# A change to a kernel

A Trainium2 kernel in raw Bass. Each change is traced through the code before it is run; then its result is given, and at the end why.

## The inputs

From the reference program:

~~~python
D_MODEL = 1024
BATCH = 1
SEQ = 512
DEPTH = 1
CHUNK = 128
RET_HEADS = 4
RET_DK = 128
RET_DV = 256
RET_QK_W = RET_HEADS * RET_DK
RET_V_W = RET_HEADS * RET_DV
SGU_GROUPS = 4
SGU_W = 1024
SGU_GW = SGU_W // SGU_GROUPS
D_FF = 2816
CONV_W = 3
ROPE_BASE = 10000.0
EPS = 1e-6
IN_SPLITS = (RET_QK_W, RET_QK_W, RET_V_W, RET_V_W, SGU_W, SGU_W, D_MODEL, D_MODEL)
IN_W = sum(IN_SPLITS)
HEAD_DIM = 64
A_HEADS = 8
A_KV_HEADS = 2
IDX_HEADS = 8
IDX_DIM = 64
TOPK_MAX = 256
B_HEADS = 8
B_KV_HEADS = 2
WINDOW = 128
Q_BLOCK = 128
D_FF_2 = 4 * D_MODEL
ROPE_THETA = 10000.0
RMS_EPS = 1e-6
LN_EPS = 1e-6
A_Q = A_HEADS * HEAD_DIM
A_KV = A_KV_HEADS * HEAD_DIM
IDX_Q = IDX_HEADS * IDX_DIM
B_Q = B_HEADS * HEAD_DIM
B_KV = B_KV_HEADS * HEAD_DIM
SPLIT_SIZES = (A_Q, A_KV, A_KV, IDX_Q, IDX_DIM, IDX_HEADS, B_Q, B_KV, B_KV, D_MODEL, D_MODEL)
D_IN = sum(SPLIT_SIZES)
_drawn_inputs = setup_inputs
def setup_inputs(seed=0):
    out = dict(first_inputs(seed))
    for name, value in second_inputs(seed + 1).items():
        if name != "x":
            out[name + "_2"] = value
    return out
def setup_inputs(seed=0):
    import zlib
    import numpy as np
    out = dict(_drawn_inputs(seed))
    spreads = {}
    factors = {'sgu_ln_b': 3.733,
     'b_spatial': 4.121,
     'conv_b': 3.042,
     'attn_norm_w_2': 8.0,
     'idx_k_norm_w_2': 8.0,
     'idx_k_norm_b_2': 8.0,
     'sinks_2': 41.012,
     'mlp_norm_w_2': 4.093,
     'final_norm_w_2': 8.05}
    for name, (base, spread) in spreads.items():
        noise = np.random.default_rng([zlib.crc32(name.encode()), seed]).standard_normal(out[name].shape)
        drawn = base * np.exp(spread * noise) if base else spread * noise
        out[name] = __import__('jax').numpy.asarray(drawn.astype(out[name].dtype))
    for name, factor in factors.items():
        out[name] = (out[name] * factor).astype(out[name].dtype)
    return out
~~~

## The kernel

This version passes the check below. Parts that the changes do not touch are left out, as marked.

~~~python
import concourse.bass as bass
from concourse import mybir
from contextlib import ExitStack
P = 128
D = 1024
S = 512
NT = S // P
KT = D // P
RET_H, RET_DK, RET_DV = 4, 128, 256
SGU_G = 4
FF = 2816
FB = FF // P
FF2 = 4096
HD = 64
HEADS, KV_HEADS = 8, 2
TOPK = min(256, S // 4)
EPS = 1e-6
NEG = -1.0e30
LOWEST = -3.0e38
STRIP = (2 * NT - 1) * P
IN1_G = 2 * RET_H * RET_DK + RET_H * RET_DV
IN1_U = IN1_G + RET_H * RET_DV
IN1_SV = IN1_U + D
IN1_AR = IN1_SV + D
IN1_AS = IN1_AR + D
IN2_AK = 512
IN2_IQ2 = 1024
IN2_BQ = 1352
IN2_BK = 1864
IN2_GA = 2120
IN2_GB = 3144
IB_W = IN2_BQ - IN2_IQ2
PAIRS = 2 * NT * HEADS
TILE = [0, 1, 2, 3, 3, 2, 1, 0]
HEAD = [0, 4, 1, 5, 2, 6, 3, 7]
GA_IN = 7
GA_PARTS = 4 * (KT - GA_IN)
PARTS = [2 + 4 * n for n in range(GA_PARTS)] + [23 + n * 11 // 13 for n in range(13)] + [34, 34, 35]
A_T_AT = [2, 3, 4, 5, 6]
def part_of(n):
    if n < GA_PARTS:
        return 0, GA_IN + n // 4, n % 4, 4
    n -= GA_PARTS
    return 1, n // 2, n % 2, 2
def attention_steps():
    steps = []
    for p in range(PAIRS // 2 + 4):
        step = []
        for kind, back in (("logits", 0), ("probs_T", 2), ("values", 3)):
            if 0 <= p - back < PAIRS // 2:
                step += [(kind, 2 * (p - back)), (kind, 2 * (p - back) + 1)]
        if p > 4 and p % 4 == 1:
            step.append(("sums", p // 4 - 1))
        if p > 4 and p % 4 == 2:
            step.append(("out_T", p // 4 - 1))
        if p > 4 * NT + 4 and p % 4 == 3:
            step.append(("o_split", p // 4 - 1))
        step += [("a_T", n) for n, at in enumerate(A_T_AT) if at == p]
        step += [("part", n) for n, at in enumerate(PARTS) if at == p]
        steps.append(step)
    return steps
def in_order(rank):
    return [e for step in ATTENTION for e in sorted(step, key=rank)]
def has_ticket(kind, n):
    if kind == "part":
        return part_of(n)[2] == part_of(n)[3] - 1
    return kind not in ("values", "sums", "o_split")
ATTENTION = attention_steps()
EVENTS = [e for step in ATTENTION for e in step]
ACT_EVENTS = in_order(lambda e: 0 if e[0] in ("probs_T", "o_split") else 1)
DVE_EVENTS = in_order(lambda e: {"logits": 2 * (e[1] % 2), "probs_T": 1}.get(e[0], 3))
TICKETED = [e for e in EVENTS if has_ticket(*e)]
RETENTION = [("scores", 0), ("scores", 1), ("values", 0), ("scores", 2), ("values", 1),
             ("scores", 3), ("values", 2), ("values", 3)]
TICKETS = [("h1", 8), ("qkvg", 8), ("conv_cols", 1), ("spatial_T", 1), ("vg", 12), ("qk_T", 8), ("g_end", 4), ("ret", 24), ("sv", 8),
           ("u", 8), ("o_T", 8), ("mix", 8), ("a_ret", 8), ("y_ret", 8), ("a_sgu", 8), ("y_sgu", 8),
           ("out1", 8), ("h2", 8), ("up1", 2 * FB), ("down1", 8), ("h3", 8),
           ("kv_iq", 4), ("iq_ik", 4), ("b_q", 4), ("b_kv_0", 2), ("i_T", 5), ("b_kv_1", 2),
           ("index1", 8), ("g_b_0", 1), ("index2", 8), ("g_b_1", 1), ("index3", 8), ("g_b_2", 1), ("b_T", 5),
           ("g_b_3", 5), ("a_q", 4), ("g_a", GA_IN), ("attention", len(TICKETED)), ("y_a", 8),
           ("out2", 8), ("h4", 8),
           ("up2_0", 16), ("down2_0", 8), ("up2_1", 16), ("down2_1", 8)]
UNITS = [("qkvg", 12), ("sv", 4), ("u", 4), ("a_ret", 4), ("y_ret", 4), ("a_sgu", 4), ("y_sgu", 4),
         ("out1", 4), ("up1", FB), ("down1", FB // 2), ("kv_iq", 2), ("iq_ik", 2), ("b_q", 2),
         ("b_kv", 1), ("g_b", 4), ("a_q", 2), ("g_a", 4), ("y_b", 2), ("y_a", 2), ("out2", 4),
         ("up2_0", 8), ("down2_0", 8), ("up2_1", 8), ("down2_1", 8)]
def starts(parts):
    at, out = 0, {}
    for name, n in parts:
        out[name] = at
        at += n
    return out, at
T0, N_TICKETS = starts(TICKETS)
ROTATING, COLUMN_BANK, VALUES_BANK = 5, 5, 6
def banks():
    out, rotating = [], 0
    for t in range(N_TICKETS):
        n = t - T0["attention"]
        if not 0 <= n < len(TICKETED):
            out.append(t % 8)
        elif TICKETED[n][0] == "part":
            out.append(COLUMN_BANK)
        else:
            out.append(rotating % ROTATING)
            rotating += 1
    return out
BANK = banks()
TURN = [BANK[:t].count(BANK[t]) for t in range(N_TICKETS)]
U0, N_UNITS = starts(UNITS)
UNIT = 2048
GIVEN = [0, *range(U0["out1"], N_UNITS)]
JOINT = {phase: U0[phase] + n - 2 for phase, n in (("out1", 4), ("down1", FB // 2), ("out2", 4), ("down2_1", 8))}
NEXT = {"out1": "up1", "down1": "kv_iq", "out2": "up2_0"}
def slot_tables():
    slot, free = {u: u % 2 for u in range(N_UNITS)}, {u: u for u in range(N_UNITS)}
    for phase, u in JOINT.items():
        slot[u], slot[u + 1] = (phase, 0), u % 2
        free[u], free[u + 1] = u - 1, u
        if phase in NEXT:
            slot[u + 2], slot[u + 3] = (u + 1) % 2, (phase, 1)
            free[u + 2], free[u + 3], free[u + 4] = u + 1, u + 1, u + 3
    return slot, free
SLOT, FREE = slot_tables()
def raw_count(u):
    return 32 * (u // 2 + u % 2)
def hi_count(u):
    return sum((v in GIVEN) == (u in GIVEN) for v in range(u + 1))
def event(kind, n):
    return T0["attention"] + TICKETED.index((kind, n))
def column_ticket(which, c):
    return event("part", next(n for n in range(len(PARTS)) if part_of(n)[:2] == (which, c) and has_ticket("part", n)))
B_KV = [T0["b_kv_0"], T0["b_kv_0"] + 1, T0["b_kv_1"], T0["b_kv_1"] + 1]
G_B = [T0["g_b_0"], T0["g_b_1"], T0["g_b_2"]] + [T0["g_b_3"] + n for n in range(5)]
G_A = [T0["g_a"] + c for c in range(GA_IN)] + [column_ticket(0, c) for c in range(GA_IN, KT)]
Y_B = [column_ticket(1, c) for c in range(KT)]
OTB_AT = 40
HI_AT = {1: U0["y_b"], GA_PARTS + 1: U0["y_b"] + 1, GA_PARTS + 9: U0["y_a"]}
def completion_order():
    order = list(range(N_TICKETS))
    for phase, h in (("out1", "h2"), ("down1", "h3"), ("out2", "h4")):
        o, h, k = T0[phase], T0[h], T0["kv_iq"]
        after = [o, o + 1, o + 2, o + 3, o + 4, h, h + 1, o + 5, o + 6, h + 2, h + 3, o + 7]
        if phase == "down1":
            after += [k, h + 4, h + 5, k + 1, h + 6, h + 7, k + 2, k + 3]
        for n, t in enumerate(after):
            order[t] = o + n
    return order
ORDER = completion_order()
class Count:
    def __init__(self, engine, sem):
        self.engine, self.sem, self.n = engine, sem, 0
    def up(self, instruction):
        instruction.then_inc(self.sem, 1)
        self.n += 1
    def wait(self):
        if self.n:
            self.engine.wait_ge(self.sem, self.n)
    def take(self, n=1):
        self.n += n
        self.engine.wait_ge(self.sem, self.n)
def two_blocks(nc: bass.Bass, a, out: bass.AP):
    f32 = mybir.dt.float32
    f32r = mybir.dt.float32r
    ALU = mybir.AluOpType
    ACT = mybir.ActivationFunctionType
    ctx = ExitStack()
    with ctx:
        BASE = (nc.sbuf_base + 31) // 32 * 32
        KB = 1024
        def at(name, shape, offset, dt=f32):
            return nc.alloc_sbuf_tensor_at(name, shape, dt, offset=int(BASE + offset))
        x = at("x", [P, NT, D], 0)
        hT_hi = at("hT_hi", [P, KT, S], 16 * KB, f32r)
        hT_lo = at("hT_lo", [P, KT, S], 32 * KB, f32r)
        h_added = at("h_added", [P, KT, S], 16 * KB)
        h_rows = at("h_rows", [P, KT, S], 32 * KB)
        raw = at("raw", [P, 2, UNIT], 48 * KB)
        w_hi = at("w_hi", [P, 2, UNIT], 64 * KB, f32r)
        w_lo = at("w_lo", [P, 2, UNIT], 80 * KB, f32r)
        gain = at("gain", [P, 2, D], 96 * KB)
        mask = at("mask", [P, NT, S], 96 * KB)
        small0 = 104 * KB
        ident = at("ident", [P, P], small0)
        rope2 = at("rope2", [P, NT, 3, HD // 2], small0 + 512)
        band = at("band", [P, 2 * P], small0 + 2048)
        conv = at("conv", [P, 4, 2 * FB], small0 + 3072)
        cells = at("cells", [P, 208], small0 + 3776)
        A = small0 + 3776 + 832
        eps = cells[:, 0:1]
        rms = cells[:, 160:168]
        rstd = cells[:, 168:176]
        sq = cells[:, 4:8]
        sink = cells[:, 8:16]
        nsink = cells[:, 16:24]
        lg = cells[:, 24:32]
        nm = cells[:, 32:48].rearrange("p (t h) -> p t h", t=2)
        rs = cells[:, 48:64].rearrange("p (t h) -> p t h", t=2)
        ri = cells[:, 64:80].rearrange("p (t h) -> p t h", t=2)
        sink_e = cells[:, 80:96].rearrange("p (t h) -> p t h", t=2)
        zero = cells[:, 176:177]
        gm = [cells[:, 96 + 8 * n:104 + 8 * n] for n in range(8)]
        v = at("v", [P, NT, RET_H * RET_DV], A)
        silu_g = at("silu_g", [P, NT, D], A + 16 * KB)
        qk = at("qk", [P, 2, NT, S], A + 32 * KB)
        o = at("o", [P, NT, RET_H, RET_DV], A + 32 * KB)
        qT = at("qT", [P, RET_H, S], A + 48 * KB)
        kT = at("kT", [P, RET_H, S], A + 56 * KB)
        sT = at("sT", [P, 2, NT, S], A + 64 * KB)
        rope_t = at("rope_t", [P, 2, S], A + 64 * KB)
        decay = at("decay", [P, 3, STRIP], A + 80 * KB)
        o_stat = at("o_stat", [P, 88], A + int(92.5 * KB))
        sv_stat = at("sv_stat", [P, 72], A + 87 * KB)
# ... lines 213 to 262 left out
        relu = at("relu", [P, HEADS, S], B2 + 70 * KB)
        sig_a = at("sig_a", [P, KT, S], B2 + 70 * KB)
        m2_lo = at("m2_lo", [P, KT, S], B2 + 70 * KB, f32r)
        m2_hi = at("m2_hi", [P, KT, S], A, f32r)
# ... lines 267 to 279 left out
        def slot_of(u):
            s = SLOT[u]
            return (w_hi[:, s, :], w_lo[:, s, :]) if s in (0, 1) else [tile[:, :] for tile in spare[s]]
        ps = ctx.enter_context(nc.psum_tensor("ps", [P, 8, S], f32))
        def sem(name):
            return ctx.enter_context(nc.semaphore(name))
# ... lines 286 to 337 left out
        probs_made = sem("probs_made")
        sigmoids_made = sem("sigmoids_made")
        sinks_arg = sem("sinks_arg")
        sinks_exp = sem("sinks_exp")
# ... lines 342 to 350 left out
        def bank(t):
            return ps[:, BANK[t], :]
        def await_psum(engine, t, i=0):
            engine.wait_ge(psum_ready, i * 8 + (ORDER[t] + 1))
        def await_evacuated(engine, t, i=0):
            engine.wait_ge(evacuated[BANK[t]], i + (TURN[t] + 1))
        block = ctx.enter_context(nc.Block())
        @block.sync
        def _(sp):
            def load(u, src, k, i=0, per=0):
                if u >= 2 or per:
                    sp.wait_ge(unit_split, i * (2 * per) + 2 * (u - 1))
                if len(src.shape) == 4:
                    dst = raw[:, u % 2, :].rearrange("p (k h n) -> p k h n", k=k, h=2)
                    parts = [(dst[:, :, h, :], src[:, :, h, :]) for h in range(2)]
                else:
                    dst = raw[:, u % 2, 0:k * src.shape[2]].rearrange("p (k n) -> p k n", k=k)
                    parts = [(dst[:, h:h + k // 2, :], src[:, h:h + k // 2, :]) for h in (0, k // 2)]
                for h, (part, of) in enumerate(parts):
                    sp.dma_start(part, of).then_inc(raw_loaded[u % 2] if u or per else first_loaded[h], 16)
            def load_heads(u, src):
                sp.wait_ge(unit_split, 2 * (u - 1))
                dst = raw[:, u % 2, :].rearrange("p (k n) -> p k n", k=4)
                for g in range(KV_HEADS):
                    of = src[g * 4 * HD:(g + 1) * 4 * HD, :].rearrange("(k p) n -> p k n", p=HD)
                    sp.dma_start(dst[g * HD:(g + 1) * HD, :, :], of).then_inc(raw_loaded[u % 2], 16)
            def load_x(t):
                sp.dma_start(x[:, t, :], a["x"][0, t * P:(t + 1) * P, :]).then_inc(x_loaded[t], 16)
            load_x(0)
            load_x(1)
            def rows(name):
                return a[name].rearrange("(k p) n -> p k n", p=P)
            def wide(name, c, n=512):
                w = rows(name)
                return [w[:, h * 4:h * 4 + 4, c:c + n] for h in range(2)]
# ... lines 386 to 410 left out
            def narrow(phase, name, c, n=4):
                for j in range(n):
                    load(U0[phase] + j, rows(name)[:, :, c + j * 256:c + j * 256 + 256], KT)
# ... lines 414 to 418 left out
            def long(phase, name, n, row0=0):
                w = rows(name)
                with sp.Fori(0, n // 2) as i:
                    for j in range(2):
                        load(U0[phase] + j, w[:, bass.ds(i * 4 + (row0 + 2 * j), 2), :], 2, i, 2)
                if n % 2:
                    load(U0[phase] + n - 1, w[:, row0 + 2 * n - 2:row0 + 2 * n, :], 2)
# ... lines 426 to 432 left out
            def load_wide2(phase, c, n=512):
                for h, src in enumerate(wide("w_in2", c, n)):
                    load(U0[phase] + h, src, 4)
# ... lines 436 to 440 left out
            load_wide2("a_q", 0)
            narrow("g_a", "w_in2", IN2_GA)
            for phase, name in (("y_b", "w_branch_b"), ("y_a", "w_branch_a")):
                for j in range(2):
                    load_heads(U0[phase] + j, a[name][:, j * 512:j * 512 + 512])
# ... lines 446 to 476 left out
            def split_all(u, end):
                if u % 2:
                    split(u)
                    u += 1
                with pool.Fori(0, (end - u) // 2) as i:
                    for s in range(2):
                        split(u + s, i)
                if (end - u) % 2:
                    split(end - 1)
# ... lines 486 to 506 left out
        def _(pe):
            h_in = Count(pe, h_made)
            def claim(t, i=0):
                if TURN[t]:
                    pe.wait_ge(evacuated[BANK[t]], i + TURN[t])
            def three(dst, a_hi, a_lo, b_hi, b_lo, start, stop):
                first = nc.tensor.matmul(dst, a_hi, b_hi, start=start, stop=False)
                nc.tensor.matmul(dst, a_hi, b_lo, start=False, stop=False)
                return first, nc.tensor.matmul(dst, a_lo, b_hi, start=False, stop=stop)
            def weights(u, k, n, i=0, per=0, wait=True):
                if wait:
                    pe.wait_ge(unit_split, i * (2 * per) + 2 * (u + 1))
                pair = slot_of(u + per)
                return [w[:, 0:k * n].rearrange("p (k n) -> p k n", k=k) for w in pair]
            def first_two_T(u, t, phase):
                for half in range(2):
# ... lines 523 to 525 left out
                    for c in range(4):
# ... lines 527 to 532 left out
                        for kk in range(KT):
                            first, last = three(ps[:, BANK[t + c], tok], hi[:, kk, cc], lo[:, kk, cc],
                                                hT_hi[:, kk, tok], hT_lo[:, kk, tok], kk == 0, kk == KT - 1)
                            if half == 0 and c % 2 == 0 and kk == 0:
                                first.then_inc(unit_started, 1)
                        if half == 1:
                            last.then_inc(psum_ready, 1)
            def column(u, t, k, n, c, r_hi, r_lo, i=0, per=0, ready=None):
                hi, lo = weights(u, k, n, i, per, wait=c == 0)
                claim(t, i)
                for kk in range(k):
                    if ready:
                        ready(kk)
                    cc = slice(c * P, (c + 1) * P)
                    first, last = three(bank(t), hi[:, kk, cc], lo[:, kk, cc], r_hi[:, kk, :],
                                        r_lo[:, kk, :], kk == 0, kk == k - 1)
                    if c == 0 and kk == 0:
                        first.then_inc(unit_started, 1)
                last.then_inc(psum_ready, 1)
            def unit_T(u, t, k, n, r_hi, r_lo, i=0, per=0, ready=None):
                for c in range(n // P):
                    column(u, t + c, k, n, c, r_hi, r_lo, i, per, None if c else ready)
            def first_unit(t):
                h_transposes("h1", 0)
                hi, lo = weights(0, 4, 512, wait=False)
                for tt in range(NT):
# ... lines 559 to 561 left out
                    for kk in range(4):
                        if tt == 0 and kk % 2 == 0:
                            pe.wait_ge(unit_split, 1 + kk // 2)
                        first, last = three(bank(t + tt), hT_hi[:, kk, tok], hT_lo[:, kk, tok], hi[:, kk, :],
                                            lo[:, kk, :], kk == 0, False)
                        if tt == 0 and kk == 0:
# ... lines 568 to 570 left out
            def unit_N(u, t, k, n, k0, start, stop, i=0, per=0, tiles=range(NT)):
                for tt in tiles:
# ... lines 573 to 577 left out
                    for kk in range(k):
                        first, last = three(ps[:, BANK[t + tt], 0:n], hT_hi[:, k0 + kk, tok],
                                            hT_lo[:, k0 + kk, tok], hi[:, kk, :], lo[:, kk, :],
                                            start and kk == 0, stop and kk == k - 1)
                        if tt == 0 and kk == 0:
# ... lines 583 to 620 left out
            def long(phase, n, l_hi, l_lo, ready, after=None):
                for j in range(n - 2):
                    unit_L(U0[phase] + j, T0[phase], 2 * j, l_hi, l_lo, j == 0, False, ready)
                if phase in JOINT:
                    last_two_L(U0[phase] + n - 2, T0[phase], 2 * n - 4, l_hi, l_lo, ready, after)
                else:
                    for j in range(n - 2, n):
                        unit_L(U0[phase] + j, T0[phase], 2 * j, l_hi, l_lo, False, j == n - 1, ready)
            def transposes(t, blocks, width=P):
                claim(t)
                for n, src in enumerate(blocks):
                    k = src.shape[0]
                    last = nc.tensor.transpose(ps[:, BANK[t], n * width:n * width + width], src, ident[0:k, 0:k])
                last.then_inc(psum_ready, 1)
            def h_transposes(phase, tt):
                h_in.take()
                for half in range(2):
                    transposes(T0[phase] + 2 * tt + half,
                               [h_rows[:, 4 * half + n, tt * P:(tt + 1) * P] for n in range(4)])
            def warm(t, n):
                for _ in range(n):
                    nc.tensor.matmul(bank(t), idle[:, 0:P], idle[:, P:P + S], start=True, stop=True)
            def await_h(phase, tt):
                for half in range(2):
                    await_evacuated(pe, T0[phase] + 2 * tt + half)
            def narrow(phase, r_hi, r_lo, ready=None):
                for j in range(4):
                    unit_T(U0[phase] + j, T0[phase] + 2 * j, KT, 256, r_hi, r_lo, ready=ready if j == 0 else None)
            def wide(phase, n=512):
                for h in range(2):
                    unit_N(U0[phase] + h, T0[phase], 4, n, 4 * h, h == 0, h == 1)
            def table_transposes():
                pe.wait_ge(tables_loaded, 16 * 9)
                transposes(T0["conv_cols"], [conv_rows[:, n, :] for n in range(4)], 2 * FB)
                transposes(T0["spatial_T"], [spatial[:, g, :] for g in range(SGU_G)])
# ... lines 656 to 703 left out
            for b in range(2):
                for h in range(2):
                    unit_N(U0["sv"] + 2 * b + h, T0["sv"] + 4 * b, 4, 512, 4 * h, h == 0, h == 1)
            narrow("u", hT_hi, hT_lo)
            for tt in range(NT):
                pe.wait_ge(o_gated, tt + 1)
# ... lines 710 to 713 left out
            for c in range(KT):
# ... lines 715 to 719 left out
                last.then_inc(psum_ready, 1)
            narrow("a_ret", hT_hi, hT_lo)
            for tt in range(NT):
                await_h("o_T", tt)
            narrow("y_ret", oT_hi, oT_lo)
            narrow("a_sgu", hT_hi, hT_lo)
            narrow("y_sgu", yT_hi, yT_lo, ready=lambda k: pe.wait_ge(lo_made, k + 1))
            long("out1", 4, mT_hi, mT_lo, ready=lambda k: pe.wait_ge(lo_made, KT + k + 1), after="h2")
            t, u = T0["up1"], U0["up1"]
            first_two_T(u, t, "h2")
            for j in range(2, 4):
                unit_T(u + j, t + 2 * j, KT, 256, hT_hi, hT_lo)
            with pe.Fori(1, FB // 4) as i:
                for j in range(4):
                    unit_T(u + j, t + 2 * j, KT, 256, hT_hi, hT_lo, i, 4)
            for j in range(FB // 4 * 4, FB):
                unit_T(u + j, t + 2 * j, KT, 256, hT_hi, hT_lo)
            long("down1", FB // 2, f_hi, f_lo, ready=lambda k: pe.wait_ge(f_made, k + 1),
                 after="h3")
            def head_pairs(src, tt, t):
                transposes(t, [src[:, tt, r * P:(r + 1) * P] for r in range(4)])
            def await_tickets(base, n):
                for t in range(base, base + n):
                    await_evacuated(pe, t)
            def index_scores(tt):
                n = (tt + 1) * P
                for h in range(HEADS):
                    t = T0[f"index{tt}"] + h
                    claim(t)
                    r = slice(HD * (h % 2), HD * (h % 2) + HD)
                    nc.tensor.matmul(ps[:, BANK[t], 0:n], qT_a[r, h // 2, tt * P:(tt + 1) * P], kT_a[r, 0:n],
                                     start=True, stop=True).then_inc(psum_ready, 1)
            def gb_column(c):
                column(U0["g_b"] + c // 2, G_B[c], KT, 256, c % 2, hT_hi, hT_lo)
            both = []
            for tt in range(NT):
                await_h("h3", tt)
                if tt == 0:
                    both = [weights(U0["kv_iq"] + h, 4, 512) for h in range(2)]
                t = T0["kv_iq"] + tt
                claim(t)
                tok = slice(tt * P, (tt + 1) * P)
                for kk in range(KT):
                    hi, lo = both[kk // 4]
                    first, last = three(bank(t), hT_hi[:, kk, tok], hT_lo[:, kk, tok], hi[:, kk % 4, :],
                                        lo[:, kk % 4, :], kk == 0, kk == KT - 1)
                    if tt == 0 and kk % 4 == 0:
                        first.then_inc(unit_started, 1)
                last.then_inc(psum_ready, 1)
                if tt < 2:
                    h_transposes("h3", tt + 2)
            wide("iq_ik", IB_W)
            wide("b_q")
            unit_N(U0["b_kv"], B_KV[0], KT, 256, 0, True, True, tiles=range(2))
            for tt in range(NT):
                pe.wait_ge(i_rotated, 3 * tt + 3)
                transposes(T0["i_T"] + tt, [kn[:, tt, 256:384], kn[:, tt, 384:512], ib[:, tt, 0:P], ib[:, tt, P:2 * P]])
            transposes(T0["i_T"] + 4, [ik2[:, tt, :, :].rearrange("p a d -> p (a d)") for tt in range(NT)])
            unit_N(U0["b_kv"], B_KV[2] - 2, KT, 256, 0, True, True, tiles=range(2, NT))
            await_tickets(T0["i_T"], 5)
            index_scores(1)
            gb_column(0)
            index_scores(2)
            gb_column(1)
            index_scores(3)
            gb_column(2)
            for tt in range(NT):
                pe.wait_ge(b_rotated, 2 * tt + 2)
                head_pairs(qn, tt, T0["b_T"] + tt)
            transposes(T0["b_T"] + 4, [bkv[:, tt, 0:P] for tt in range(NT)])
            for c in range(3, KT):
                gb_column(c)
            wide("a_q")
            for j in range(GA_IN // 2):
                unit_T(U0["g_a"] + j, T0["g_a"] + 2 * j, KT, 256, hT_hi, hT_lo)
            column(U0["g_a"] + 3, G_A[6], KT, 256, 0, hT_hi, hT_lo)
            def column_part(n):
                which, c, part, parts = part_of(n)
                if which == 0:
                    u, t, k, width, cc, r_hi, r_lo = U0["g_a"] + c // 2, G_A[c], KT, 256, c % 2, hT_hi, hT_lo
                else:
                    u, t, k, width, cc, r_hi, r_lo = U0["y_b"] + c // 4, Y_B[c], 4, 512, c % 4, oTb_hi, oTb_lo
                if part == 0:
                    if which == 1 and c == 0:
                        pe.wait_ge(lo_made, 2 * KT + NT)
                    claim(t)
                hi, lo = weights(u, k, width, wait=part == 0 and cc == 0)
                col = slice(cc * P, (cc + 1) * P)
                for kk in range(k * part // parts, k * (part + 1) // parts):
                    first, last = three(bank(t), hi[:, kk, col], lo[:, kk, col], r_hi[:, kk, :], r_lo[:, kk, :],
                                        kk == 0, kk == k - 1)
                    if cc == 0 and kk == 0:
                        first.then_inc(unit_started, 1)
                if part == parts - 1:
                    last.then_inc(psum_ready, 1)
            def swa_value(kb, g):
                return bkv[:, kb, P + g * HD:P + (g + 1) * HD]
            def dsa_value(kb, g):
                return kn[:, kb, P + g * HD:P + (g + 1) * HD]
            await_tickets(T0["b_T"], 5)
            for kind, s in EVENTS:
                if kind == "part":
                    column_part(s)
                    continue
                if kind == "a_T":
                    t = event("a_T", s)
                    if s < NT:
                        pe.wait_ge(a_rotated, 2 * s + 2)
                        head_pairs(qn, s, t)
                    else:
                        transposes(t, [kn[:, tt, 0:P] for tt in range(NT)])
                    continue
                if kind == "out_T":
                    t = event("out_T", s)
                    pe.wait_ge(ri_made, s + 1)
                    transposes(t, [wide_ri[:, s % 2, n * P:(n + 1) * P] for n in range(4)])
                    continue
                if kind in ("sums", "o_split"):
                    continue
                turn, h = s // HEADS, HEAD[s % HEADS]
                branch, tt = turn // NT, TILE[turn]
                k0 = 0 if branch else max(tt - 1, 0)
                nk = tt + 1 - k0
                if kind == "logits":
                    t = event("logits", s)
                    q, k = (qT_a, kT_a) if branch else (qT_b, kT_b)
                    if branch and s == NT * HEADS:
                        for n in range(5):
                            await_evacuated(pe, event("a_T", n))
                    claim(t)
                    r = slice(HD * (h // 4), HD * (h // 4) + HD)
                    nc.tensor.matmul(ps[:, BANK[t], 0:nk * P], q[r, h % 4, tt * P:(tt + 1) * P],
                                     k[r, k0 * P:(tt + 1) * P], start=True, stop=True).then_inc(psum_ready, 1)
                elif kind == "probs_T":
                    pe.wait_ge(probs_made, s + 1)
                    transposes(event("probs_T", s), [probs[:, s % 4, n * P:(n + 1) * P] for n in range(nk)])
                elif s % 2 == 0:
                    value = dsa_value if branch else swa_value
                    b = VALUES_BANK + turn % 2
                    if s % HEADS == 0 and turn < 2:
                        await_evacuated(pe, max(t for t in range(T0["attention"]) if BANK[t] == b))
                    elif s % HEADS == 0:
                        pe.wait_ge(o_made, turn - 1)
                    for g in range(KV_HEADS):
                        await_evacuated(pe, event("probs_T", s + g))
                    col = slice(h % 4 * P, (h % 4 + 1) * P)
                    for n in range(nk):
                        for g in range(KV_HEADS):
                            last = nc.tensor.matmul(ps[g * HD:(g + 1) * HD, b, col], value(k0 + n, g),
                                                    probs_T[:, (s + g) % 4, n * P:(n + 1) * P],
                                                    start=n == 0, stop=n == nk - 1)
# ... lines 871 to 873 left out
            for j in range(2):
                unit_T(U0["y_a"] + j, T0["y_a"] + 4 * j, 4, 512, oTa_hi, oTa_lo)
            long("out2", 4, m2_hi, m2_lo, ready=lambda k: pe.wait_ge(lo_made, 2 * KT + NT + k + 1), after="h4")
            for half in range(2):
# ... lines 878 to 880 left out
                for j in range(2 if half == 0 else 0, 8):
                    unit_T(u + j, t + 2 * j, KT, 256, hT_hi, hT_lo)
                long(f"down2_{half}", 8, f2_hi, f2_lo,
                     ready=lambda k, half=half: pe.wait_ge(f2_made, 16 * half + k + 1))
        FIRST_ACT = [("B", 0), ("B", 1), ("W", 0), ("W", 1), ("C", 0), ("B", 2), ("B", 3), ("C", 1), ("C", 2), ("C", 3)]
        FIRST_DVE = [("B", 0), ("W", 0), ("C", 0), ("B", 1), ("B", 2), ("C", 1), ("B", 3), ("C", 2), ("C", 3)]
        STEPS = [("A", 0), ("B", 0), ("A", 1), ("C", 0), ("B", 1), ("A", 2), ("C", 1), ("B", 2),
                 ("A", 3), ("C", 2), ("B", 3), ("C", 3)]
        @block.scalar
        def _(act):
# ... lines 891 to 895 left out
            def evacuate(t, dst, func, src=None):
                await_psum(act, t)
                nc.scalar.activation(dst, bank(t) if src is None else src, func).then_inc(evacuated[BANK[t]], 1)
            def give_hi(u, i=0, per=0, started=False, n=UNIT):
                s = u % 2
                act.wait_ge(raw_loaded[s], i * (16 * per) + raw_count(u))
                if started:
                    act.wait_ge(unit_started, FREE[u])
                nc.scalar.activation(slot_of(u)[0][:, 0:n], raw[:, s, 0:n], ACT.Copy).then_inc(hi_given, 1)
            def load_gain(n, src):
                act.dma_start(gain[:, n, :], src.partition_broadcast(P)).then_inc(gains_loaded, 16)
            def boundary(kind, tin, tout):
                step.up(nc.scalar.activation(sq[:, 1:2], eps, ACT.Sqrt))
                for which, tt in FIRST_ACT if kind == "none" else STEPS:
# ... lines 910 to 950 left out
                    elif which == "C" and tout is not None:
                        for half in range(2):
                            t = tout + 2 * tt + half
                            await_psum(act, t)
                            hi_out.up(nc.scalar.activation(
                                hT_hi[:, 4 * half:4 * half + 4, tt * P:(tt + 1) * P],
                                bank(t).rearrange("p (k n) -> p k n", k=4), ACT.Copy))
            act.dma_start(gain[0:1, 0, :], a["g_pre_mix"][None, :]).then_inc(gains_loaded, 16)
# ... lines 959 to 963 left out
            def decay_exp(h):
                act.wait_ge(decay_arg, h + 1)
                nc.scalar.activation(decay[:, h % 2, :], decay[:, h % 2, :], ACT.Exp).then_inc(decay_made, 1)
# ... lines 967 to 1023 left out
            for c in range(KT):
                evacuate(T0["a_ret"] + c, mT[:, c, :], ACT.Sigmoid)
            for c in range(KT):
                evacuate(T0["a_sgu"] + c, sgu_gate[:, c, :], ACT.Sigmoid)
            for c in range(KT):
                if c in (5, 7):
                    give_hi(U0["out1"] + (c - 5) // 2, started=True)
                hot_in.take()
                hi_out.up(nc.scalar.activation(mT_hi[:, c, :], mT[:, c, :], ACT.Copy))
            for u in range(JOINT["out1"], U0["up1"] + 2):
                give_hi(u, started=True)
            boundary("norm", T0["out1"], T0["h2"])
            give_hi(U0["up1"] + 2, started=True)
            await_evacuated(act, T0["h2"] + 7)
            load_gain(0, a["g_post_ffn"])
            load_gain(1, a["attn_norm"])
            def up_unit(j, i=0):
# ... lines 1041 to 1049 left out
                if j or not isinstance(i, int):
                    give_hi(U0["up1"] + j + 2, i, 4)
                await_evacuated(act, t, i)
                nc.scalar.activation(taps[:, j % 2, 0, :], taps[:, j % 2, 0, :],
# ... lines 1054 to 1061 left out
                    up_unit(j, i)
            for j in range(FB // 4 * 4, FB):
                up_unit(j)
            for u in range(U0["down1"] + 2, U0["kv_iq"] + 2):
                give_hi(u, started=True)
            boundary("norm", T0["down1"], T0["h3"])
            for n, name in enumerate(("ik_norm_w", "ik_norm_b")):
                act.dma_start(ik_gain[:, n, :], a[name].partition_broadcast(P)).then_inc(ik_gain_loaded, 16)
            def evacuate_pairs(t, dst):
                evacuate(t, dst.rearrange("p (r g d) -> p g r d", r=4, g=2), ACT.Copy,
                         bank(t).rearrange("p (g r d) -> p g r d", g=2, r=4))
            def evacuate_T(base, dst):
                for tt in range(NT):
                    evacuate(base + tt, dst[:, :, tt * P:(tt + 1) * P], ACT.Copy,
                             bank(base + tt).rearrange("p (r n) -> p r n", r=4))
            def index_positive(tt):
                n = (tt + 1) * P
                for h in range(HEADS):
                    s = (tt - 1) * HEADS + h
                    t = T0[f"index{tt}"] + h
                    await_psum(act, t)
                    if s >= HEADS:
                        act.wait_ge(hot, 2 * KT + s - HEADS + 1)
                    nc.scalar.activation(relu[:, h, 0:n], ps[:, BANK[t], 0:n],
                                         ACT.Relu).then_inc(evacuated[BANK[t]], 1)
            def evacuate_bkv(tt):
                evacuate(B_KV[tt], bkv[:, tt, :], ACT.Copy, ps[:, BANK[B_KV[tt]], 0:2 * P])
            def gate_b(c):
                evacuate(G_B[c], sig_b[:, c, :], ACT.Sigmoid)
            give_hi(U0["iq_ik"], started=True, n=4 * IB_W)
            for tt in range(NT):
                evacuate(T0["kv_iq"] + tt, kn[:, tt, :], ACT.Copy)
            give_hi(U0["iq_ik"] + 1, started=True, n=4 * IB_W)
            give_hi(U0["b_q"], started=True)
            for tt in range(NT):
                t = T0["iq_ik"] + tt
                evacuate(t, ib[:, tt, :], ACT.Copy, ps[:, BANK[t], 0:IB_W])
            give_hi(U0["b_q"] + 1, started=True)
            act.wait_ge(ik_stats, NT)
            nc.scalar.activation(ik_stat[:, 40:44], ik_stat[:, 25:33:2], ACT.Sqrt, bias=eps).then_inc(ik_rms, 1)
            give_hi(U0["b_kv"], started=True)
            for tt in range(NT):
                evacuate_pairs(T0["b_q"] + tt, qn[:, tt, :])
            give_hi(U0["g_b"], started=True)
            evacuate_bkv(0)
            evacuate_bkv(1)
            evacuate_T(T0["i_T"], qT_a)
            evacuate(T0["i_T"] + 4, kT_a[:, :], ACT.Copy)
            evacuate_bkv(2)
            evacuate_bkv(3)
            index_positive(1)
            give_hi(U0["g_b"] + 1, started=True)
            gate_b(0)
            index_positive(2)
            gate_b(1)
            index_positive(3)
            give_hi(U0["g_b"] + 2, started=True)
            gate_b(2)
            evacuate_T(T0["b_T"], qT_b)
            evacuate(T0["b_T"] + 4, kT_b[:, :], ACT.Copy)
            gate_b(3)
            give_hi(U0["g_b"] + 3, started=True)
            gate_b(4)
            gate_b(5)
            give_hi(U0["a_q"], started=True)
            gate_b(6)
            gate_b(7)
            give_hi(U0["a_q"] + 1, started=True)
            give_hi(U0["g_a"], started=True)
            for tt in range(NT):
                evacuate_pairs(T0["a_q"] + tt, qn[:, tt, :])
            give_hi(U0["g_a"] + 1, started=True)
            act.wait_ge(hot, 2 * KT + (NT - 1) * HEADS)
            for c in range(GA_IN):
                evacuate(G_A[c], sig_a[:, c, :], ACT.Sigmoid)
                if c in (1, 3):
                    give_hi(U0["g_a"] + c // 2 + 2, started=True)
            for kind, s in ACT_EVENTS:
                if kind == "logits":
                    turn, h = s // HEADS, HEAD[s % HEADS]
                    nk = TILE[turn] + 1 if turn >= NT else min(TILE[turn] + 1, 2)
                    if s % HEADS == 0 and turn >= 2:
                        act.wait_ge(ri_made, turn - 1)
                    await_evacuated(act, event("logits", s))
                    nc.scalar.activation(probs[:, s % 4, 0:nk * P], probs[:, s % 4, 0:nk * P], ACT.Exp,
                                         bias=nm[:, turn % 2, h:h + 1], scale=-1.0,
                                         accum_out=rs[:, turn % 2, h:h + 1]).then_inc(probs_made, 1)
                    if s % HEADS == HEADS - 1 and turn < NT:
                        act.wait_ge(sinks_arg, turn + 1)
                        nc.scalar.activation(sink_e[:, turn % 2, :], sink_e[:, turn % 2, :],
                                             ACT.Exp).then_inc(sinks_exp, 1)
                    k = s - OTB_AT
                    if k == 0:
                        act.wait_ge(o_made, NT)
                    if 0 <= k < NT:
                        hi_out.up(nc.scalar.activation(oTb_hi[:, k, :], oTb[:, k, :], ACT.Copy))
                elif kind == "probs_T" and s % 2:
                    turn = s // HEADS
                    nk = TILE[turn] + 1 if turn >= NT else min(TILE[turn] + 1, 2)
                    t = event("probs_T", s)
                    if s >= 4:
                        act.wait_ge(values_made[1], s // 2 - 1)
                    evacuate(t, probs_T[:, s % 4, 0:nk * P], ACT.Copy, ps[:, BANK[t], 0:nk * P])
                elif kind == "out_T":
                    t = event("out_T", s)
                    if s:
                        act.wait_ge(o_made, s)
                    evacuate(t, ri_T[:, :], ACT.Copy)
                elif kind == "o_split":
                    tok = slice(TILE[s] * P, (TILE[s] + 1) * P)
                    act.wait_ge(o_made, s + 1)
                    hi_out.up(nc.scalar.activation(oTa_hi[:, :, tok], oTb[:, :, tok], ACT.Copy))
                elif kind == "a_T":
                    t = event("a_T", s)
                    if s < NT:
                        evacuate(t, qT_a[:, :, s * P:(s + 1) * P], ACT.Copy, bank(t).rearrange("p (r n) -> p r n", r=4))
                    else:
                        evacuate(t, kT_a[:, :], ACT.Copy)
                elif kind == "part":
                    which, c, part, parts = part_of(s)
                    if which == 0 and part == parts - 1:
                        evacuate(G_A[c], sig_a[:, c, :], ACT.Copy)
                    if s in HI_AT:
                        give_hi(HI_AT[s], started=True)
            nc.scalar.activation(sig_a[:, GA_IN:KT, :], sig_a[:, GA_IN:KT, :], ACT.Sigmoid).then_inc(sigmoids_made, 1)
            give_hi(U0["y_a"] + 1, started=True)
            await_evacuated(act, event("logits", PAIRS - 1))
            load_gain(0, a["mlp_norm"])
            load_gain(1, a["final_norm"])
            hot_in.n += (NT - 1) * HEADS
            for c in range(KT):
                if c == 4:
                    give_hi(U0["out2"], started=True)
                elif c == 7:
                    give_hi(U0["out2"] + 1, started=True)
                hot_in.take()
                hi_out.up(nc.scalar.activation(m2_hi[:, c, :], sig_a[:, c, :], ACT.Copy))
            for u in range(JOINT["out2"], U0["up2_0"] + 2):
                give_hi(u, started=True)
            boundary("plain", T0["out2"], T0["h4"])
            give_hi(U0["up2_0"] + 2, started=True)
            for half in range(2):
                for i in range(2):
                    for j in range(8):
                        t = T0[f"up2_{half}"] + j
                        await_evacuated(act, t, i)
                        nc.scalar.activation(f2_t[:, j % 4, :], f2_t[:, j % 4, :], ACT.Square).then_inc(squared, 1)
                        act.wait_ge(squared, i * 8 + (16 * half + j + 1))
                        nc.scalar.activation(f2_hi[:, bass.ds(i * 8 + j, 1), :], f2_t[:, j % 4:j % 4 + 1, :],
                                             ACT.Copy).then_inc(f2_hi_made, 1)
                        u = U0[f"up2_{half}"] + 4 * i + j // 2 + 2
                        if j % 2 and u != U0["up2_0"] + 2:
                            give_hi(u)
                after = U0["up2_1"] if half == 0 else N_UNITS
                for u in range(U0[f"down2_{half}"] + 2, min(after + 2, N_UNITS)):
                    give_hi(u, started=True)
            boundary("plain", T0["down2_1"], None)
            act.wait_ge(out_made, NT + 1)
            act.dma_start(out[0, S - P:S, D // 2:D], out_rows[:, NT - 1, D // 2:D]).then_inc(stored, 16)
        @block.vector
        def _(dve):
            step = Count(dve, dve_step)
            rms_in = Count(dve, rms_made)
            h_out = Count(dve, h_made)
            hi_in = Count(dve, hi_made)
            hot_out = Count(dve, hot)
            lo_out = Count(dve, lo_made)
            V = nc.vector
            def boundary(kind, tin, tout, post, pre):
                for which, tt in FIRST_DVE if kind == "none" else STEPS:
                    c = 2 * tt + (which == "B")
                    tok = slice(tt * P, (tt + 1) * P)
                    if which == "A" and kind == "norm":
                        rms_in.take()
                        step.up(V.reciprocal(rstd[:, c:c + 1], rms[:, c:c + 1]))
                        step.wait()
                        for half in range(2):
                            t = tin + 2 * tt + half
                            V.scalar_tensor_tensor(h_added[:, 4 * half:4 * half + 4, tok],
                                                   bank(t).rearrange("p (k n) -> p k n", k=4), rstd[:, c:c + 1],
                                                   gain[:, post, half * 512:half * 512 + 512].rearrange(
                                                       "p (k n) -> p k n", k=4),
                                                   ALU.mult, ALU.mult).then_inc(evacuated[BANK[t]], 1)
                        for half in range(2):
                            await_evacuated(dve, tin + 2 * tt + half)
                        row = x[:, tt, :].rearrange("p (k n) -> p k n", k=KT)
                        V.tensor_tensor(row, row, h_added[:, :, tok], ALU.add).then_inc(x_added, 1)
                    elif which == "A" and kind == "plain":
                        for half in range(2):
                            t = tin + 2 * tt + half
                            cc = slice(half * 512, half * 512 + 512)
                            await_psum(dve, t)
                            V.tensor_tensor(x[:, tt, cc], bank(t), x[:, tt, cc], ALU.add).then_inc(evacuated[BANK[t]], 1)
                            if tout is None and tt == NT - 1:
                                await_evacuated(dve, t)
                                step.up(V.tensor_tensor(out_rows[:, tt, cc], x[:, tt, cc], gain[:, pre, cc], ALU.mult))
                    elif which == "W":
                        dve.wait_ge(first_hi, 1)
                        half = slice(0, UNIT // 2)
                        V.tensor_tensor(w_lo[:, 0, half], raw[:, 0, half], w_hi[:, 0, half].bitcast(f32),
# ... lines 1262 to 1290 left out
                    elif which == "C" and tout is not None:
                        for half in range(2):
                            t = tout + 2 * tt + half
                            dst = (slice(None), slice(4 * half, 4 * half + 4), slice(tt * P, (tt + 1) * P))
                            hi_in.take()
                            V.tensor_tensor(hT_lo[dst], bank(t).rearrange("p (k n) -> p k n", k=4),
                                            hT_hi[dst].bitcast(f32), ALU.subtract).then_inc(evacuated[BANK[t]], 1)
            def low(u, n=UNIT):
                hi, lo = slot_of(u)
                dve.wait_ge(hi_given, hi_count(u))
                for c in (slice(0, n // 2), slice(n // 2, n)):
                    V.tensor_tensor(lo[:, c], raw[:, u % 2, c], hi[:, c].bitcast(f32),
                                    ALU.subtract).then_inc(unit_split, 1)
# ... lines 1304 to 1359 left out
            def decay_args(h):
                if h:
                    dve.wait_ge(decay_arg, h)
                step.up(V.tensor_scalar(decay[:, h % 2, :], distance[:, :], 0.0, lg[:, h:h + 1], ALU.max, ALU.mult))
                step.up(V.tensor_scalar(decay[:, 2, :], distance[:, :], 0.0, gm[0][:, 4 + h:5 + h], ALU.min, ALU.mult))
                step.wait()
                V.tensor_tensor(decay[:, h % 2, :], decay[:, h % 2, :], decay[:, 2, :], ALU.add).then_inc(decay_arg, 1)
# ... lines 1367 to 1435 left out
            def y_low(c):
                hi_in.take()
                lo_out.up(V.tensor_tensor(yT_lo[:, c, :], uT[:, c, :], yT_hi[:, c, :].bitcast(f32), ALU.subtract))
# ... lines 1439 to 1452 left out
            def gate(t, gates, g_ticket, c):
                await_psum(dve, t)
                await_evacuated(dve, g_ticket)
                V.tensor_tensor(gates[:, c, :], bank(t), gates[:, c, :], ALU.mult).then_inc(evacuated[BANK[t]], 1)
            def gate_and_merge(base, gates, other, merged, g_tickets, hi, lo, other_tickets, late=None):
                def low(c):
                    hi_in.take()
                    lo_out.up(V.tensor_tensor(lo[:, c, :], merged[:, c, :], hi[:, c, :].bitcast(f32), ALU.subtract))
                for c in range(KT):
                    if c == late:
                        dve.wait_ge(sigmoids_made, 1)
                    gate(base + c, gates, g_tickets[c], c)
                    await_evacuated(dve, base + c)
# ... lines 1466 to 1470 left out
            def columns(phase):
                return [T0[phase] + c for c in range(KT)]
# ... lines 1473 to 1602 left out
            for kind, s in DVE_EVENTS:
# ... lines 1604 to 1660 left out
                elif kind == "part" and has_ticket("part", s) and part_of(s)[0] == 1:
                    c = part_of(s)[1]
                    gate(Y_B[c], sig_b, G_B[c], c)
            gate_and_merge(T0["y_a"], sig_a, sig_b, sig_a, G_A, m2_hi, m2_lo, Y_B, late=GA_IN)
            dve.wait_ge(gains_loaded, 16 * 9)
            low(U0["up2_0"])
# ... lines 1667 to 1688 left out
_INS = {"x": "x", "g_pre_mix": "g_pre_mix", "w_in": "w_in", "ret_decay_logit": "ret_decay_logit",
# ... lines 1690 to 1697 left out
_LAYERED = {"attn_norm", "w_in2", "ik_norm_w", "ik_norm_b", "w_branch_a", "w_branch_b", "w_out2",
            "mlp_norm", "w_up2", "w_down2"}
def _tables(np):
    def rope(half):
        inv = (1.0 / (10000.0 ** (np.arange(half, dtype=np.float64) / half))).astype(np.float32)
        ang = np.arange(S, dtype=np.float32)[:, None] * inv[None, :]
        c, s = np.cos(ang.astype(np.float64)), np.sin(ang.astype(np.float64))
        t = np.stack([c, -s, s], axis=1).astype(np.float32)
        return np.ascontiguousarray(t.reshape(NT, P, 3, half).transpose(1, 0, 2, 3))
    q, k = np.arange(P)[:, None], np.arange(P)[None, :]
    band = np.concatenate([np.where(k > q, 0.0, NEG), np.where(k <= q, 0.0, NEG)], axis=1)
    distance = np.arange(STRIP)[None, :] - (NT - 1) * P - np.arange(P)[:, None]
    return {"rope1": rope(RET_DK // 2), "rope2": rope(HD // 2), "band": band.astype(np.float32),
            "distance": distance.astype(np.float32), "ident": np.eye(P, dtype=np.float32)}
def kernel(**inputs):
# ... lines 1713 to 1718 left out
    def declare(name, array):
        arrays[f"in_{name}"] = array
        a[name] = nc.dram_tensor(f"in_{name}", array.shape, _mybir.dt.from_np(array.dtype),
                                 kind="ExternalInput").ap()
# ... lines 1723 to 1728 left out
    out = nc.dram_tensor("out", (1, S, D), _mybir.dt.float32, kind="ExternalOutput").ap()
# ... lines 1730 to 1733 left out
~~~

## The check

Each version is built for the chip and then run in the instruction-level simulator with its race detector on. The run must end, and the outputs must be finite and agree with the reference within bounds. A version can fail by a data race, a semaphore race, a deadlock, NaN or inf, wrong values, a read of memory that it has not written, or a refusal by the build. The simulator fills memory that was never written with NaN and refuses most reads of bytes that still belong to an earlier tile.

## Change 1, to the kernel above

~~~diff
--- before.py
+++ after.py
@@ -33,7 +33,7 @@
 PAIRS = 2 * NT * HEADS
 TILE = [0, 1, 2, 3, 3, 2, 1, 0]
 HEAD = [0, 4, 1, 5, 2, 6, 3, 7]
-GA_IN = 7
+GA_IN = 8
 GA_PARTS = 4 * (KT - GA_IN)
 PARTS = [2 + 4 * n for n in range(GA_PARTS)] + [23 + n * 11 // 13 for n in range(13)] + [34, 34, 35]
 A_T_AT = [2, 3, 4, 5, 6]
@@ -134,7 +134,7 @@
 G_A = [T0["g_a"] + c for c in range(GA_IN)] + [column_ticket(0, c) for c in range(GA_IN, KT)]
 Y_B = [column_ticket(1, c) for c in range(KT)]
 OTB_AT = 40
-HI_AT = {1: U0["y_b"], GA_PARTS + 1: U0["y_b"] + 1, GA_PARTS + 9: U0["y_a"]}
+HI_AT = {1: U0["y_b"] + 1, 9: U0["y_a"]}
 def completion_order():
     order = list(range(N_TICKETS))
     for phase, h in (("out1", "h2"), ("down1", "h3"), ("out2", "h4")):
@@ -792,7 +792,6 @@
             wide("a_q")
             for j in range(GA_IN // 2):
                 unit_T(U0["g_a"] + j, T0["g_a"] + 2 * j, KT, 256, hT_hi, hT_lo)
-            column(U0["g_a"] + 3, G_A[6], KT, 256, 0, hT_hi, hT_lo)
             def column_part(n):
                 which, c, part, parts = part_of(n)
                 if which == 0:
@@ -1134,8 +1133,8 @@
             act.wait_ge(hot, 2 * KT + (NT - 1) * HEADS)
             for c in range(GA_IN):
                 evacuate(G_A[c], sig_a[:, c, :], ACT.Sigmoid)
-                if c in (1, 3):
-                    give_hi(U0["g_a"] + c // 2 + 2, started=True)
+                if c in (1, 3, 6):
+                    give_hi(U0["g_a"] + (c + 4) // 2, started=True)
             for kind, s in ACT_EVENTS:
                 if kind == "logits":
                     turn, h = s // HEADS, HEAD[s % HEADS]
@@ -1183,7 +1182,6 @@
                         evacuate(G_A[c], sig_a[:, c, :], ACT.Copy)
                     if s in HI_AT:
                         give_hi(HI_AT[s], started=True)
-            nc.scalar.activation(sig_a[:, GA_IN:KT, :], sig_a[:, GA_IN:KT, :], ACT.Sigmoid).then_inc(sigmoids_made, 1)
             give_hi(U0["y_a"] + 1, started=True)
             await_evacuated(act, event("logits", PAIRS - 1))
             load_gain(0, a["mlp_norm"])
~~~

### Trace

1. The diff, hunk by hunk.
   - `GA_IN` goes 7 to 8. This reaches `GA_PARTS`, `PARTS`, `part_of`, the ticket table ("g_a", GA_IN), `TICKETED`, `BANK`, `TURN`, `G_A`, and `late=GA_IN`.
   - `HI_AT` becomes `{1: U0["y_b"] + 1, 9: U0["y_a"]}`.
   - PE drops the single `column(U0["g_a"] + 3, ...)`.
   - The ACT gate loop gives weight units at c in (1, 3, 6), with index `U0["g_a"] + (c + 4) // 2`. It touches `w_hi`, `raw`, `raw_loaded`, `unit_started`, `hi_given`.
   - ACT drops the late Sigmoid over `sig_a[:, GA_IN:KT, :]` and its increment of `sigmoids_made`.

2. The part tables. `GA_PARTS = 4 * (8 - 8) = 0`, so `PARTS` holds 13 + 3 = 16 entries: 23, 23, 24, 25, 26, 27, 28, 28, 29, 30, 31, 32, 33, 34, 34, 35. `part_of(0)` is (1, 0, 0, 2), `part_of(8)` is (1, 4, 0, 2), `part_of(15)` is (1, 7, 1, 2). All eight y_b columns have two parts, and step 35 exists, since p runs to 32 + 4 - 1. `G_A` takes eight tickets from `T0["g_a"]` and none from `column_ticket(0, c)`. The tables agree.

3. Removed column on PE. Does column 6 or 7 go missing? `range(GA_IN // 2)` is now 0..3, and each `unit_T` with n=256 computes two columns. Unit g_a+3 yields tickets g_a+6 and g_a+7, with one `unit_started` increment at c == 0. Closed by `for c in range(n // P)`.

4. Removed Sigmoid. Who still waits on `sigmoids_made`? The printed wait is `if c == late: dve.wait_ge(sigmoids_made, 1)` with late = 8 and c in 0..7, so it is never issued. Columns 0..7 all receive `ACT.Sigmoid` in the `range(GA_IN)` loop, and `gate` waits `await_evacuated(dve, g_ticket)`. Nothing printed is left hanging here.

5. Unit numbers, needed for the give calls. Summing `UNITS`: out1 starts at 36, up1 40, down1 62, kv_iq 73, iq_ik 75, b_q 77, b_kv 79, g_b 80, a_q 84, g_a 86, y_b 90, y_a 92, out2 94. Thus g_a is 86..89 and y_b is 90, 91.

6. The gives in the gate loop.
   - c = 1: (1 + 4) // 2 = 2, unit 88. Formerly 1 // 2 + 2 = 2, the same.
   - c = 3: 7 // 2 = 3, unit 89. The same.
   - c = 6: 10 // 2 = 5, unit 91, which is y_b + 1.

   Is unit 90 given somewhere else? The old table gave it by `HI_AT[1]`. The new table has 1: 91 and 9: 92, and the following plain call is `give_hi(U0["y_a"] + 1)`, unit 93. No printed call gives unit 90, and unit 91 appears twice.

7. Does the call at c = 6 complete? `give_hi(91, started=True)` first waits `raw_loaded[1]` for `raw_count(91)` = 32 * (45 + 1) = 1472. The load of 91 needs `unit_split` at 2 * 90 = 180, which is units 0..89 split; that is attainable from the gives of 88 and 89. Next it waits `unit_started` for `FREE[91]`. The `JOINT` units are 38, 71, 96 and the last pair of down2_1, so 91 is untouched and `FREE[91] = 91`. Starts count one per unit, so 91 needs the first matmul of unit 90.

8. Can PE start unit 90? In `column_part(0)`, `weights(90, ...)` waits `unit_split` for 2 * 91 = 182, two increments beyond units 0..89. The split of 90 must take its high part: 90 lies in `GIVEN`, and the printed `low` waits `hi_given` for `hi_count(90)` = 1 + (90 - 36 + 1) = 56. The body of the pool's `split` is partly left out; whichever engine splits 90, the high part of a `GIVEN` unit after unit 0 comes from ACT's `give_hi`. Gives so far are unit 0 and units 36..89, which is 55. The 56th increment would be the blocked call itself.

9. Could `hi_given` move some other way? The printed increment sits after `act.wait_ge(unit_started, FREE[u])` in the same ACT stream, so nothing later on ACT passes it. The cycle is: ACT needs start 91, PE needs split 182, the split needs give 56, and give 56 sits behind ACT's wait.

10. A second closure exists even sooner on PE. Unit 90's first part sits at attention step 23, while ("probs_T", 0) at step 2 waits `probs_made` for 1. ACT increments that only in the `ACT_EVENTS` loop, after the gate loop. PE therefore stops at step 2 and never gets near unit 90; ACT stays in c = 6. This would close a cycle even had c = 6 named unit 91 with 90 already given.

11. Remaining places. The repeated give of 91 at part 1 is never reached. Ticket g_a+7 and the attention tickets are claimed generically by `claim` with `TURN`, so the renumbering alone shows no conflict before the stop.

12. Weighing. The table changes and the dropped Sigmoid close. The gate-loop index skips unit 90 and asks for 91 before unit 90 can start, which holds on every schedule because it rests on counts alone. ACT should stop at c = 6, then PE at the first transposed probabilities, and DVE, pool and sync behind them. The forecast is a hang.

Verdict before the run: it deadlocks (chance of passing: 2 in 100).

### Result

The version deadlocked.

~~~text
DeadlockException: Deadlock detected!
simulate(): machine quiescent with 34 timeline(s) still parked — deadlock:
  core 0 I-11403: parked on SemWait { wait: SyncWait { sync_type: semaphore, id: 120, ant_name: Some("psum_ready"), wait_mode: sem_ge_imm, wait_value: Some(280), wait_reg: None }, receive_overhead_ns: 7 }
  core 0 I-479: parked on SemWait { wait: SyncWait { sync_type: semaphore, id: 110, ant_name: Some("unit_split"), wait_mode: sem_ge_imm, wait_value: Some(182), wait_reg: None }, receive_overhead_ns: 0 }
  core 0 I-5550: parked on SemWait { wait: SyncWait { sync_type: semaphore, id: 124, ant_name: Some("evacuated3"), wait_mode: sem_ge_imm, wait_value: Some(35), wait_reg: None }, receive_overhead_ns: 29 }
  core 0 I-771: parked on SemWait { wait: SyncWait { sync_type: semaphore, id: 109, ant_name: Some("hi_given"), wait_mode: sem_ge_reg, wait_value: None, wait_reg: Some("Pool_tmp_768") }, receive_overhead_ns: 35 }
[cut]
~~~

## Trying a fix

Step 6 names the fault, steps 7 to 9 its wait: give 91 precedes 90. Value 182 on `unit_split` fits sync's load of 92. `evacuated3` 35 needs ticket 275, `G_A[7]`, behind ACT's c = 6; 280 on `psum_ready` is logits 3. The c = 6 give must name unit 90.

~~~diff
--- before.py
+++ after.py
@@ -1135,5 +1135,5 @@
                 evacuate(G_A[c], sig_a[:, c, :], ACT.Sigmoid)
                 if c in (1, 3, 6):
-                    give_hi(U0["g_a"] + (c + 4) // 2, started=True)
+                    give_hi(U0["g_a"] + (c + 3) // 2, started=True)
             for kind, s in ACT_EVENTS:
                 if kind == "logits":
~~~

The gives become 88, 89 and 90, then 91, 92 and 93, each once. `FREE[90]` is 90, met by the first matmul of unit 89, which precedes the `G_A[6]` result ACT has just evacuated. Parts 1 and 9 follow the starts of units 90 and 91. The attention tickets shift by one, but y_a keeps its tickets. The remaining risk is left-out split code that depends on where unit 90 used to be given. Chance of passing: 92 in 100.

The patched version passed the check.

The pass confirms that naming unit 90 at c = 6 ends the deadlock; the patched version was not run on a chip. The cause says "give 91 precedes 90", but no printed call of the failing version gives 90 at all. The patch cures the fault and gives up no part of the change. By the code, a give of 90 at c = 7 would end the deadlock too. The sentence "The attention tickets shift by one" holds only for those before the old ticket of gate column 7 (part 3, step 14); the later ones keep their numbers. The left-out split code named as a risk did no harm.

## Why change 1 failed

An in-order stream cannot pass its own wait: the rule comes from the code. Before the change, `HI_AT` gave unit 90 at part 1 and unit 91 at part `GA_PARTS + 1` = 5, after part 4 had started unit 90. The cycle uses only kernel semaphores, so a chip would hang too (not run).

The trace in hindsight. The forecast of a hang was right. Steps 6 to 9 decided it: index 5 means unit 91, and the 56th give sits behind ACT's wait.

Step 10 is false in "PE therefore stops at step 2". ACT's stop leaves ticket 275 unevacuated, so PE stops in attention step 1, at the claim for logits 3. Step 12 repeats the error with "PE at the first transposed probabilities".

Step 11 is right that the renumbering alone makes no conflict, since the patched version has the same tickets. Ticket 275 shares bank 3 with logits 3, and that holds PE only because ACT has stopped. The repeated give of 91 lies past the stop; the patched version gives 91 once among the printed calls.

Step 8 leaned on the left-out `split`. I-771, parked on `hi_given`, supports it.

To carry over. When a change moves or renumbers weight handoffs in an in-order stream, list every unit given in order, and check that every count it waits for can be reached without a give, an evacuation or any other increment that comes later in the same stream.
